# A change to a kernel

A Trainium2 kernel in Tile. Each change is traced through the code before it is run; then its result is given, and at the end why.

## The inputs

From the reference program:

~~~python
D_MODEL = 1024
BATCH = 1
SEQ = 2048
DEPTH = 1
DEC_BATCH = 8
DEC_SEQ = 1
PAST_LEN = 2048
PAGE_SIZE = 128
SSM_WIDTH = D_MODEL
SSM_GROUP = 16
SSM_GROUPS = SSM_WIDTH // SSM_GROUP
SSM_STATE = 64
SSM_CHUNK = 128
N_HEADS = 16
HEAD_DIM = D_MODEL // N_HEADS
N_KV_HEADS = 4
KV_GROUP = N_HEADS // N_KV_HEADS
ATTN_WIDTH = N_HEADS * HEAD_DIM
KV_WIDTH = N_KV_HEADS * HEAD_DIM
WINDOW = 128
ATTN_BLOCK = WINDOW
N_BUCKETS = 32
MAX_DISTANCE = WINDOW
NEG_INF = -1e30
LN_EPS = 1e-5
DEEPNORM_ALPHA = (2 * DEPTH) ** 0.25
DEEPNORM_BETA = (8 * DEPTH) ** -0.25
SPLITS = (SSM_WIDTH, SSM_WIDTH, ATTN_WIDTH, KV_WIDTH, KV_WIDTH, ATTN_WIDTH, D_MODEL, D_MODEL)
D_IN = SSM_WIDTH * 2 + ATTN_WIDTH * 2 + KV_WIDTH * 2 + D_MODEL * 2
kernel_name = "hybrid_s5_swa_gated_decoder_step"
~~~

The reference program's inputs, by name, type and shape:

~~~text
x_prompt: float32 [1, 2048, 1024]
x_sample: float32 [8, 1, 1024]
c_prompt: float32 [1, 1024]
c_sample: float32 [8, 1024]
state_ssm_re: float32 [1, 8, 64, 64]
state_ssm_im: float32 [1, 8, 64, 64]
cache_swa_k: float32 [1, 8, 128, 4, 64]
cache_swa_v: float32 [1, 8, 128, 4, 64]
w_ada: float32 [1, 1024, 3072]
b_ada: float32 [1, 3072]
w_in: float32 [1, 1024, 6656]
ssm_lambda_re: float32 [1, 64, 64]
ssm_lambda_im: float32 [1, 64, 64]
ssm_log_delta: float32 [1, 64]
ssm_b_re: float32 [1, 64, 64, 16]
ssm_b_im: float32 [1, 64, 64, 16]
ssm_c_re: float32 [1, 64, 16, 64]
ssm_c_im: float32 [1, 64, 16, 64]
ssm_d: float32 [1, 1024]
w_glu: float32 [1, 1024, 1024]
b_glu: float32 [1, 1024]
attn_sinks: float32 [1, 16]
rel_bias: float32 [32, 16]
w_branch_s: float32 [1, 1024, 1024]
w_branch_a: float32 [1, 1024, 1024]
w_out: float32 [1, 1024, 1024]
ln_g: float32 [1, 1024]
ln_b: float32 [1, 1024]
~~~

## The kernel

This version passes the check below. Parts that the changes do not touch are left out, as marked.

~~~python
import math
from contextlib import ExitStack
import numpy as np
import concourse.bass as bass
import concourse.tile as tile
from concourse import mybir
F32 = mybir.dt.float32
F32R = mybir.dt.float32r
I32 = mybir.dt.int32
AF = mybir.ActivationFunctionType
OP = mybir.AluOpType
AX = mybir.AxisListType
PSUM = bass.MemoryType.PSUM
DRAM = bass.MemoryType.DRAM
D = 1024
T = 2048
NS = 8
KT = 8
ORD = (0, 3, 1, 4, 2)
G = 64
# ... lines 21 to 31 left out
class Trunk:
    def __init__(self, tc, I, O):
        self.tc, self.nc, self.I, self.O = tc, tc.nc, I, O
    def pool(self, es, name, bufs=1, space=None):
        kw = {"space": space} if space is not None else {}
        return es.enter_context(self.tc.tile_pool(name=name, bufs=bufs, reuse_waits="tile", **kw))
    def split_w(self, parts, st=None):
# ... lines 39 to 43 left out
        hi = self.wp.tile([128, KT, 128], F32R, name="whi")
        lo = self.wp.tile([128, KT, 128], F32R, name="wlo")
        nc.scalar.copy(hi, st)
        nc.vector.tensor_tensor(lo, st, hi, op=OP.subtract)
# ... lines 48 to 52 left out
        ps = self.gp.tile([128, 512], F32, name="acc")
# ... lines 54 to 58 left out
    def chunk_k(self, ps, W, X, c, k):
        (hi, lo), (xh, xl), n = W, X[c], CH[c][1]
        for i, (w, x) in enumerate(((hi, xh), (hi, xl), (lo, xh))):
            self.nc.tensor.matmul(ps[:, :n], w[:, k, :], x[:, k, :], start=(k == 0 and i == 0), stop=(k == KT - 1 and i == 2))
    def products(self, jobs, X, nxt=None, tick=None, first=ORD):
        for i, (parts, evac, begin, end) in enumerate(jobs):
# ... lines 65 to 68 left out
            for ci, c in enumerate(ORD if i else first):
# ... lines 70 to 85 left out
    def phase_in(self):
        nc, I = self.nc, self.I
        es = self.es
        self.cp = self.pool(es, "const")
        self.wp = self.pool(es, "wts", 2)
        self.dp = self.pool(es, "scr", 1, DRAM)
        self.ev = self.pool(es, "ev", 2)
        self.xA = self.pool(es, "xA")
        self.tes = ExitStack()
        cp, dp = self.pool(self.tes, "constA"), self.dp
        self.ident = cp.tile([128, 128], F32, name="ident")
        self.cT = cp.tile([128, KT, 9], F32, name="cT")
        self.dT = cp.tile([16, G], F32, name="dT")
        self.qs = cp.tile([128, 8, NS], F32, name="qs")
        self.ks = cp.tile([128, 2, NS], F32, name="ks")
        self.zas = cp.tile([128, 8, NS], F32, name="zas")
# ... lines 102 to 106 left out
        self.vD = dp.tile([T + NS, 256], F32, name="vD")
        self.gateD = dp.tile([9, D], F32, name="gateD")
        self.biasD = dp.tile([16, 128 * 384], F32, name="biasD")
        for nm in ("zs", "gs", "ga", "ys", "pa", "m"):
            setattr(self, nm + "D", [dp.tile([128, T + NS], F32, name=f"{nm}D{i}") for i in range(8)])
        for nm in ("za", "oz"):
            setattr(self, nm + "P", [dp.tile([4, 128, T + NS], F32, name=f"{nm}P{i}") for i in range(2)])
            setattr(self, nm + "D", [getattr(self, nm + "P")[m // 4][m % 4] for m in range(8)])
# ... lines 115 to 120 left out
        with ExitStack() as pes:
            p = self.pool(pes, "p0")
            pp = self.pool(pes, "p0ps", 1, PSUM)
# ... lines 124 to 126 left out
            nc.sync.dma_start(self.ident, I["c_ident"])
# ... lines 128 to 130 left out
            pt = pp.tile([128, KT, 9], F32, name="tr", bufs=4)
            for k in range(KT):
                nc.tensor.transpose(pt[:, k, :], c9[:, k * 128:(k + 1) * 128], self.ident[:9, :9])
            nc.vector.tensor_copy(self.cT, pt)
            c32 = p.tile([128, KT, 32], F32, name="c32")
            nc.gpsimd.memset(c32, 0.0)
            nc.scalar.copy(c32[:, :, :9], pt)
            bn = p.tile([16, 128], F32, name="bn")
            nc.sync.dma_start(bn, I["b_ada"][0, :2 * D].rearrange("(k p) -> k p", p=128))
            pt = pp.tile([128, 16], F32, name="tr", bufs=4)
            nc.tensor.transpose(pt, bn, self.ident[:16, :16])
            bT = p.tile([128, 16], F32, name="bT")
            nc.vector.tensor_copy(bT, pt)
            b1 = p.tile([128, KT], F32, name="b1")
            nc.vector.tensor_scalar(b1, bT[:, KT:], 1.0, None, op0=OP.add)
            pm = pp.tile([128, 4, 128], F32, name="pm")
# ... lines 147 to 155 left out
            def ada(k):
                for q in range(KT):
                    for e in range(2):
                        n = 2 * e + q % 2
                        nc.tensor.matmul(pm[32 * n:32 * n + 32, k % 4], c32[:, q], was[k // 2][:, k % 2, e, q],
                                         start=(q < 2), stop=(q >= KT - 2), tile_position=(0, 32 * n))
                md = p.tile([128, 128], F32, name="md", bufs=2)
                nc.scalar.copy(md, pm[:, k % 4])
                pt = pp.tile([128, 4, 32], F32, name="tr", bufs=4)
                nc.tensor.transpose(pt, md, self.ident)
                for o, b, e in ((sh, bT, 0), (sc, b1, 1)):
                    nc.vector.tensor_copy(o[:, k], pt[:, 2 * e, :9])
                    nc.vector.scalar_tensor_tensor(o[:, k], pt[:, 2 * e + 1, :9], b[:, k:k + 1], o[:, k], op0=OP.add, op1=OP.add)
# ... lines 169 to 173 left out
            for ci, c in enumerate(ORD + (None,)):
                if c is not None:
                    o, n = CH[c]
                    xh = self.xA.tile([128, KT, n], F32R, name=f"hh{c}", tag=f"xh{n}", bufs=3 if n == 512 else 1)
                    xl = self.xA.tile([128, KT, n], F32R, name=f"hl{c}", tag=f"xl{n}", bufs=3 if n == 512 else 1)
# ... lines 179 to 198 left out
                for k in range(KT):
                    if c is not None:
                        while len(pts) <= min(k + (2 if ci == 0 else 0), KT - 1):
                            pt = pp.tile([128, 512], F32, name="tr", bufs=4)
                            for t in range(nt):
                                nc.tensor.transpose(pt[:, t * 128:(t + 1) * 128], xs[t][:, len(pts) * 128:(len(pts) + 1) * 128],
                                                    self.ident)
                            pts.append(pt)
                        pt = pts[k]
# ... lines 208 to 210 left out
                        nc.scalar.activation(xh[:, k, :m], pt[:, :m], AF.Identity, bias=sh[:, k, 0:1], scale=sc[:, k, 0:1])
                        if k in (2, 5):
                            nc.scalar.activation(h[:, :m], pt[:, :m], AF.Identity, bias=sh[:, k, 0:1], scale=sc[:, k, 0:1])
                        else:
                            nc.vector.tensor_scalar(h[:, :m], pt[:, :m], sc[:, k, 0:1], sh[:, k, 0:1], op0=OP.mult, op1=OP.add)
                        (nc.gpsimd if k in (0, 3, 6) else nc.vector).tensor_tensor(xl[:, k, :m], h[:, :m], xh[:, k, :m],
                                                                                  op=OP.subtract)
# ... lines 218 to 223 left out
                if ci == 1:
                    self.early = self.ev.tile([128, 512], F32, name="early", tag="ev")
                    nc.scalar.copy(self.early, acc1)
                if c == 4:
                    x = p.tile([8, D], F32, name="x", bufs=8)
                    nc.sync.dma_start(x, I["x_sample"].rearrange("b s d -> (b s) d"))
                    pt = pp.tile([128, KT, 8], F32, name="tr", bufs=4)
                    for k in range(KT):
                        nc.tensor.transpose(pt[:, k, :], x[:, k * 128:(k + 1) * 128], self.ident[:8, :8])
                    h = p.tile([128, KT, 8], F32, name="hs")
                    nc.vector.tensor_tensor(h, pt, sc[:, :, 1:9], op=OP.mult)
                    nc.vector.tensor_tensor(h, h, sh[:, :, 1:9], op=OP.add)
                    nc.vector.tensor_copy(xh[:, :, 256:264], h)
                    nc.vector.tensor_tensor(xl[:, :, 256:264], h, xh[:, :, 256:264], op=OP.subtract)
# ... lines 238 to 241 left out
    def _cmul(self, eng, o, a, b, t1, t2):
        (orr, oi), (ar, ai), (br, bi) = o, a, b
        tt = eng.tensor_tensor
        tt(t1, ar, br, op=OP.mult)
        tt(t2, ai, bi, op=OP.mult)
        tt(orr, t1, t2, op=OP.subtract)
        tt(t1, ar, bi, op=OP.mult)
        tt(t2, ai, br, op=OP.mult)
        tt(oi, t1, t2, op=OP.add)
    def _exp(self, p, out, x):
# ... lines 252 to 256 left out
        v.tensor_scalar(kf, xc, 1.4426950408889634, MG + 127.0, op0=OP.mult, op1=OP.add)
        ti = p.tile([128, G], I32, name="e_i")
        v.tensor_scalar(ti, kf.bitcast(I32), 23, None, op0=OP.logical_shift_left)
        v.tensor_scalar(kf, kf, MG + 127.0, None, op0=OP.subtract)
        r = p.tile([128, G], F32, name="e_r")
        v.scalar_tensor_tensor(r, kf, -0.693359375, xc, op0=OP.mult, op1=OP.add)
        v.scalar_tensor_tensor(r, kf, 2.12194440e-4, r, op0=OP.mult, op1=OP.add)
        co = [1.0 / math.factorial(i) for i in range(8)]
        v.tensor_scalar(xc, r, co[7], co[6], op0=OP.mult, op1=OP.add)
        for i in range(5, -1, -1):
            v.tensor_tensor(xc, xc, r, op=OP.mult)
            v.tensor_scalar(xc, xc, co[i], None, op0=OP.add)
        v.tensor_tensor(out, xc, ti.bitcast(F32), op=OP.mult)
    def ssm_prep(self):
        nc, tc, I = self.nc, self.tc, self.I
        v = nc.vector
        p, pq, pp = self.prp, self.prp, self.sps
# ... lines 274 to 287 left out
        pl = pp.tile([128, 2, G], F32, name="tr")
        for s in range(2):
            nc.tensor.transpose(pl[:, s, :], nat[:, s].rearrange("g s p -> g (s p)"), self.ident[:64, :64])
        lr, li = small("lr"), small("li")
        v.tensor_copy(lr, pl[:, 0])
        v.tensor_copy(li, pl[:, 1])
        yield
        self._exp(p, dt, dt)
        yield
# ... lines 297 to 299 left out
        yield
# ... lines 301 to 303 left out
        v.tensor_scalar(kf, th, 1.0 / (2 * math.pi), MG, op0=OP.mult, op1=OP.add)
        v.tensor_scalar(kf, kf, MG, None, op0=OP.subtract)
# ... lines 306 to 308 left out
        for cc in (c1, c2, c3):
            v.scalar_tensor_tensor(th, kf, -cc, th, op0=OP.mult, op1=OP.add)
        v.tensor_scalar(th, th, -math.pi, math.pi, op0=OP.max, op1=OP.min)
        sn, hf, cs = small("sn"), small("hf"), small("cs")
        nc.scalar.activation(sn, th, AF.Sin)
        nc.scalar.activation(hf, th, AF.Sin, scale=0.5)
        v.tensor_tensor(cs, hf, hf, op=OP.mult)
        v.tensor_scalar(cs, cs, -2.0, 1.0, op0=OP.mult, op1=OP.add)
        ar, ai = small("ar"), small("ai")
        v.tensor_tensor(ar, mag, cs, op=OP.mult)
        v.tensor_tensor(ai, mag, sn, op=OP.mult)
        yield
        t1, t2 = small("t1"), small("t2")
        nr, den = small("nr"), small("den")
        v.tensor_scalar(nr, ar, -1.0, None, op0=OP.add)
        v.tensor_tensor(den, lr, lr, op=OP.mult)
        v.tensor_tensor(t1, li, li, op=OP.mult)
        v.tensor_tensor(den, den, t1, op=OP.add)
        v.reciprocal(den, den)
        cr, ci = small("cr"), small("ci")
        v.tensor_tensor(t1, nr, lr, op=OP.mult)
        v.tensor_tensor(t2, ai, li, op=OP.mult)
        v.tensor_tensor(t1, t1, t2, op=OP.add)
        v.tensor_tensor(cr, t1, den, op=OP.mult)
        v.tensor_tensor(t1, ai, lr, op=OP.mult)
        v.tensor_tensor(t2, nr, li, op=OP.mult)
        v.tensor_tensor(t1, t1, t2, op=OP.subtract)
        v.tensor_tensor(ci, t1, den, op=OP.mult)
        crs, cis = signed("crs", cr, "dt"), signed("cis", ci, "lr")
        yield
# ... lines 339 to 342 left out
        e = (cs, sn)
        for i in range(3):
            n = (small(f"ec{i}", ("e_x", "hf", "nr")[i]), small(f"es{i}", ("e_r", "th", "den")[i]))
            self._cmul(v, n, e, e, t1, t2)
            e = n
        e8 = e
        for i in range(4):
            tg = (("e_x", "e_r"), ("hf", "th"), ("e_x", "e_r"), ("mag", "li"))[i]
            n = (small(f"fc{i}", tg[0]), small(f"fs{i}", tg[1]))
            self._cmul(v, n, e, e, t1, t2)
            e = n
        e128 = e
        yield
# ... lines 356 to 360 left out
        for k in range(2, 9):
            h = k // 2
            self._cmul(v, (pw[:, 0, k, :], pw[:, 1, k, :]), (pw[:, 0, h, :], pw[:, 1, h, :]),
                       (pw[:, 0, k - h, :], pw[:, 1, k - h, :]), t1, t2)
        yield
        hn = p.tile([64, NS, 2, 64], F32, name="hn", tag="pk", bufs=2)
        nc.sync.dma_start(hn[:, :, 0, :], I["state_ssm_re"][0].rearrange("b g p -> g b p"))
        nc.sync.dma_start(hn[:, :, 1, :], I["state_ssm_im"][0].rearrange("b g p -> g b p"))
        ph = pp.tile([128, NS, G], F32, name="tr")
        for b in range(NS):
            nc.tensor.transpose(ph[:, b, :], hn[:, b].rearrange("g s p -> g (s p)"), self.ident[:64, :64])
        hold = p.tile([128, G, NS], F32, name="hold")
        v.tensor_copy(hold, ph.rearrange("p b g -> p g b"))
        hs = p.tile([128, G, NS], F32, name="hs", tag="bn")
        v.tensor_scalar(hs[0:64], hold[64:128], -1.0, None, op0=OP.mult)
        v.tensor_copy(hs[64:128], hold[0:64])
        ah = p.tile([128, G, NS], F32, name="ah")
        v.tensor_tensor(ah, hold, ar[:, :, None].to_broadcast([128, G, NS]), op=OP.mult)
        v.tensor_tensor(hs, hs, ai[:, :, None].to_broadcast([128, G, NS]), op=OP.mult)
        v.tensor_tensor(ah, ah, hs, op=OP.add)
        yield
        dn = p.tile([64, 16], F32, name="dn")
        nc.sync.dma_start(dn, I["ssm_d"][0].rearrange("(g c) -> g c", c=16))
        pd = pp.tile([16, G], F32, name="tr")
        nc.tensor.transpose(pd, dn, self.ident[:64, :64])
# ... lines 386 to 389 left out
        yield
        def fetch(qd):
            gs = slice(qd * 16, qd * 16 + 16)
# ... lines 393 to 405 left out
        for qd in range(4):
            g0 = qd * 16
            gs = slice(g0, g0 + 16)
# ... lines 409 to 418 left out
            v.tensor_tensor(pk[:, :, oBB:oBB + 16], q1, q2, op=OP.add)
            v.tensor_tensor(q1, bn[:, 1], bc(crs), op=OP.mult)
            v.tensor_tensor(q2, bn[:, 0], bc(ci), op=OP.mult)
            v.tensor_tensor(pk[:, :, oBBs:oBBs + 16], q1, q2, op=OP.subtract)
            yield
            pc = pp.tile([128, 2, 2, 128], F32, name="tr")
            for s in range(2):
                for q in range(2):
                    nc.tensor.transpose(pc[:, s, q, :], cn[:, s, q, :], self.ident)
# ... lines 428 to 439 left out
            yield
            for oC, oS, e, first in ((oC1, oS1, e8, 1), (oC2, oS2, e128, 0)):
                if first:
# ... lines 443 to 449 left out
                lv = 1 if first else 2
                while lv < 16:
                    if first:
# ... lines 453 to 466 left out
                v.tensor_tensor(q1, q1, q2, op=OP.add)
                v.tensor_scalar(q1, q1, -0.5, 1.5, op0=OP.mult, op1=OP.add)
# ... lines 469 to 471 left out
                if not first:
                    v.tensor_scalar(pk[:, :, oN2:oN2 + 16], S, -1.0, None, op0=OP.mult)
                yield
            nc.sync.dma_start(self.packD[qd], pk)
            yield
    def u_job(self, up, m):
# ... lines 478 to 483 left out
        def evac(c, ps):
# ... lines 485 to 487 left out
            nc.scalar.copy(u[:, :, 8 + o // 8:8 + (o + n) // 8], ps[:, :n].rearrange("p (n j) -> p j n", j=8))
            if c == 4:
                nc.scalar.copy(u[:, 0, 0:8], ps[:, 256:264])
                nc.scalar.copy(u[:, 7, 264:272], ps[:, 256:264])
# ... lines 492 to 505 left out
    def kq_job(self, m):
        nc = self.nc
        def evac(c, ps):
            o, n = CH[c]
            z = self.ev.tile([128, 512], F32, name="kq", tag="ev")
            nc.scalar.copy(z[:, :n], ps[:, :n])
            n -= n % 256
            nc.scalar.dma_start((self.kD[m] if m < 2 else self.qD[(m - 2) // 4][(m - 2) % 4])[:, o:o + n], z[:, :n])
            if c == 4:
                nc.gpsimd.tensor_copy(self.ks[:, m, :] if m < 2 else self.qs[:, m - 2, :], z[:, 256:264])
            if c == 4 and m < 2:
                pt = self.sps.tile([128, 2, 128], F32, name="tr", bufs=1)
                nc.tensor.transpose(pt[:, 0], z[:, 128:256], self.ident)
                nc.tensor.transpose(pt[:8, 1], z[:, 256:264], self.ident)
                kn = self.ev.tile([128, 2, 128], F32, name="kn", tag="ev")
                nc.vector.tensor_copy(kn[:, 0], pt[:, 0])
                nc.vector.tensor_copy(kn[:8, 1], pt[:8, 1])
                ms = slice(m * 128, (m + 1) * 128)
                nc.sync.dma_start(self.O["pk"][0, 0].rearrange("w g d -> w (g d)")[:, ms], kn[:, 0])
                nc.sync.dma_start(self.O["sk"][0, :, 127].rearrange("b g d -> b (g d)")[:, ms], kn[:8, 1])
        w = self.I["w_in"][0]
        return (self.cols(w, K0 + m * 128) if m < 2 else self.cols(w, Q0 + (m - 2) * 128)), evac, None, None
    def raw_job(self, i):
        nc = self.nc
        c0, m, dst = self.rawq[i]
        def evac(c, ps):
            o, n = CH[c]
            z = self.ev.tile([128, 512], F32, name="zr", tag="ev")
            nc.scalar.copy(z[:, :n], ps[:, :n])
            nc.scalar.dma_start(dst[:, o:o + n], z[:, :n])
        return self.raw_parts(i), evac, None, None
    def raw_parts(self, i):
        c0, m, _ = self.rawq[i]
        return self.cols(self.I["w_in"][0], c0 + m * 128)
    def gate(self, p):
        nc, I = self.nc, self.I
# ... lines 542 to 548 left out
        for k in range(KT):
            w = p.tile([128, D], F32, name="wg")
            nc.sync.dma_start(w, wa[k * 128:(k + 1) * 128, 2 * D:])
            for n in range(4):
                nc.tensor.matmul(pg[32 * n:32 * n + 9], self.cT[:, k, :], w[:, n * 256:(n + 1) * 256],
                                 start=(k == 0), stop=(k == KT - 1), tile_position=(0, 32 * n))
            yield
        for n in range(4):
            r = slice(32 * n, 32 * n + 9)
            nc.vector.tensor_tensor(gr[r], gr[r], pg[r], op=OP.add)
            nc.sync.dma_start(self.gateD[:, n * 256:(n + 1) * 256], gr[r])
        yield
    def phase1(self, ues, up):
        nc, I = self.nc, self.I
        w = I["w_in"][0]
        with ExitStack() as ses:
            self.sps = self.pool(ses, "sp1", 2, PSUM)
            with ues, ExitStack() as es:
                self.prp = self.pool(es, "prep")
# ... lines 568 to 576 left out
                self.products(jobs, self.X, self.cols(w, ZA0), self.every(3, side), first=ORD[1:])
                for _ in side:
                    pass
            with ExitStack() as es:
                p = self.pool(es, "p1z", 2)
                side = self.gate(p)
                self.products([self.za_job(m) for m in range(2)], self.X, self.cols(w, ZA0 + 256), self.every(2, side))
                for _ in side:
                    pass
                self.v_proj(p)
        for nm, src in (("sk", "cache_swa_k"), ("sv", "cache_swa_v")):
            self.tc.keep_in_program_order(
                nc.sync.dma_start(self.O[nm][0, :, 0:127].rearrange("b w g d -> b w (g d)"),
                                  I[src][0, :, 1:128].rearrange("b w g d -> b w (g d)")))
    def v_proj(self, p):
        nc, I = self.nc, self.I
# ... lines 593 to 596 left out
        nc.scalar.copy(vh, st)
        nc.vector.tensor_tensor(vl, st, vh, op=OP.subtract)
        for c, (o, n) in enumerate(CH):
            xh, xl = self.X[c]
            for t in range((n + 127) // 128):
# ... lines 602 to 604 left out
                ts = slice(t * 128, t * 128 + mt)
                for k in range(KT):
                    for x, w in ((xh, vh), (xh, vl), (xl, vh)):
                        nc.tensor.matmul(ps[:mt, :256], x[:, k, ts], w[:, k, :], start=(i == 0), stop=(i == 23))
                        i += 1
                vt = self.ev.tile([128, 256], F32, name="vt", tag="ev")
                nc.scalar.copy(vt[:mt], ps[:mt, :256])
                if mt == 128:
                    nc.scalar.dma_start(self.vD[o + t * 128:o + t * 128 + 128], vt)
                else:
                    nc.scalar.dma_start(self.vD[T:T + NS], vt[:8])
                    nc.sync.dma_start(self.O["sv"][0, :, 127].rearrange("b g d -> b (g d)"), vt[:8])
        nc.sync.dma_start(self.O["pv"][0, 0].rearrange("w g d -> w (g d)"), self.vD[T - 128:T])
    @staticmethod
    def pipeline(units, stages, ii):
        n = len(units)
        for t in range(ii * (n - 1) + len(stages)):
            for u in range(n):
                s = t - ii * u
                if 0 <= s < len(stages):
                    stages[s](units[u])
            yield
    def ssm_pairs(self, p, pp, ii):
# ... lines 628 to 636 left out
        def load(s):
            pr = s["pr"]
            m, gl = divmod(2 * pr, 8)
            qd, gi = divmod(2 * pr, 16)
# ... lines 641 to 646 left out
        def b_mat(s):
# ... lines 648 to 654 left out
            v.tensor_tensor(bt, bt, b2, op=OP.add)
            rot_tables(s, 0)
        def rot_tables(s, g):
            pk = s["pk"]
            if g == 0:
                s["rot"] = p.tile([128, 2, 2, 256], F32, name="rot")
                s["cs"], s["sn"] = s["rot"][:, 0], s["rot"][:, 1]
# ... lines 662 to 665 left out
            def lo(o):
                return pk[:, g, None, None, o:o + 16].to_broadcast(B)
            ov = s["rot"][:, :, g].rearrange("p e (a b) -> p e a b", a=16)
            v.tensor_tensor(ov, up(oC2), lo(oC1), op=OP.mult)
            v.tensor_tensor(tm.rearrange("p e (a b) -> p e a b", a=16), up(oN2), lo(oS1), op=OP.mult)
            v.tensor_tensor(s["rot"][:, :, g], s["rot"][:, :, g], tm, op=OP.add)
        def c_mat(s):
            pk = s["pk"]
            ps = pp.tile([128, 2, 128], F32, name="tr", bufs=1)
            for g in range(2):
                nc.tensor.transpose(ps[:, g], s["bt"][:, g].rearrange("p c j -> p (c j)"), self.ident)
            s["bl"] = p.tile([128, 2, 128], F32, name="bl", bufs=1)
            nc.scalar.copy(s["bl"], ps)
# ... lines 679 to 684 left out
            v.tensor_tensor(ce, ce, c2, op=OP.add)
            rot_tables(s, 1)
        def t_mat(s):
            pr, pk, ce = s["pr"], s["pk"], s["ce"]
            ps = pp.tile([64, 128], F32, name="tr", bufs=1)
            dg = p.tile([64, 16], F32, name="dg", bufs=1)
            kt = p.tile([64, 128], F32, name="kt", tag="tm", bufs=1)
            for g in range(2):
                nc.tensor.matmul(ps[32 * g:32 * g + 32], pk[:, g, oBB:oBB + 32], ce[:, g, 0:8].rearrange("p k c -> p (k c)"),
                                 start=True, stop=True, tile_position=(0, 32 * g))
            for g in range(2):
                gq.tensor_tensor(dg[32 * g:32 * g + 16], self.ident[:16, :16],
                                 self.dT[:, 2 * pr + g:2 * pr + g + 1].to_broadcast([16, 16]), op=OP.mult)
            nc.scalar.copy(kt, ps)
            for g in range(2):
                r = slice(32 * g, 32 * g + 16)
                v.tensor_tensor(kt[r, 0:16], dg[r], ps[r, 0:16], op=OP.add)
            td = tD[pr % 2]
# ... lines 703 to 707 left out
        def x_in(s):
            pk, cs, sn = s["pk"], s["cs"], s["sn"]
            xp = pp.tile([128, 2, 512], F32, name="xp", bufs=1)
            for g in range(2):
                nc.tensor.matmul(xp[:, g, :264], s["bl"][:, g], s["u"][:, g, 8:272], start=True, stop=True)
            t1 = s["t1"] = p.tile([128, 2, 256], F32, name="t1", bufs=1)
# ... lines 714 to 716 left out
            v.tensor_tensor(t1, X, cs, op=OP.mult)
            v.tensor_tensor(t2[0:64], X[64:128], sn[64:128], op=OP.mult)
            v.tensor_tensor(t2[64:128], X[0:64], sn[0:64], op=OP.mult)
            pr = s["pr"]
            v.tensor_tensor(self.hnew[:, 2 * pr:2 * pr + 2], pk[:, :, oAH:oAH + 8], xp[:, :, 256:264], op=OP.add)
            v.tensor_tensor(t1, t1, t2, op=OP.add)
        def scan(s):
            pk, cs, sn, t1 = s["pk"], s["cs"], s["sn"], s["t1"]
            for g in range(2):
                v.tensor_tensor_scan(t1[:, g], pk[:, g, oR8:oR8 + 1].to_broadcast([128, 256]), t1[:, g], 0.0,
                                     op0=OP.mult, op1=OP.add)
# ... lines 728 to 731 left out
            v.tensor_tensor(t2[0:64], t1[64:128], sn[64:128], op=OP.mult)
            v.tensor_tensor(t2[64:128], t1[0:64], sn[0:64], op=OP.mult)
            v.tensor_tensor(t1, t1, cs, op=OP.mult)
            v.tensor_tensor(t2, t1, t2, op=OP.subtract)
            pr = s["pr"]
            gq.tensor_copy(self.sfin[:, 2 * pr:2 * pr + 2], S[:, :, 264])
        def y_out(s):
            m, gl = s["m"], s["gl"]
            yp = pp.tile([128, 2, 512], F32, name="yp", bufs=1)
# ... lines 741 to 748 left out
        def gap(s):
            pass
        stages = [load, gap, b_mat, c_mat, t_mat, x_in, gap, scan, gap, gap, gap, y_out]
        return self.pipeline([{"pr": i} for i in range(32)], stages, ii)
    def states_out(self, p, pp):
        nc, O = self.nc, self.O
        pt = pp.tile([64, 128], F32, name="tr", bufs=1)
        nc.tensor.transpose(pt, self.sfin, self.ident)
        st = p.tile([64, 128], F32, name="sfo", bufs=1)
        nc.vector.tensor_copy(st, pt)
        nc.sync.dma_start(O["pr"][0, 0], st[:, 0:64])
        nc.sync.dma_start(O["pi"][0, 0], st[:, 64:128])
        for h in range(2):
            pt = pp.tile([64, 4, 128], F32, name="tr", bufs=1)
            for b in range(4):
                nc.tensor.transpose(pt[:, b], self.hnew[:, :, h * 4 + b], self.ident)
            st = p.tile([64, 4, 128], F32, name="hno", bufs=1)
            nc.vector.tensor_copy(st, pt)
            nc.sync.dma_start(O["sr"][0, h * 4:h * 4 + 4].rearrange("b g p -> g b p"), st[:, :, 0:64])
            nc.sync.dma_start(O["si"][0, h * 4:h * 4 + 4].rearrange("b g p -> g b p"), st[:, :, 64:128])
    def phase2(self, n2, ii):
        self.rawq = [(ZS0, m, self.zsD[m]) for m in range(8)] + [(GS0, m, self.gsD[m]) for m in range(8)] + \
                    [(GA0, m, self.gaD[m]) for m in range(8)]
        with ExitStack() as es:
            pp = self.sps = self.pool(es, "sp2", 2, PSUM)
            p = self.pool(es, "p2", 2)
            self.hnew = p.tile([128, G, NS], F32, name="hnew", bufs=1)
            self.sfin = p.tile([128, G], F32, name="sfin", bufs=1)
            side = self.ssm_pairs(p, pp, ii)
            jobs = [self.za_job(m) for m in range(2, 8)] + [self.kq_job(m) for m in range(10)] + [self.raw_job(i) for i in range(n2)]
            self.products(jobs, self.X, self.raw_parts(n2), lambda: next(side, None))
            for _ in side:
                pass
            self.states_out(p, pp)
    def softmax(self, p, t1, mx, sk, nh, kw):
        nc = self.nc
        v = nc.vector
        v.tensor_reduce(mx, t1[:, :, kw], axis=AX.X, op=OP.max)
        v.tensor_tensor(mx, mx, sk, op=OP.max)
        nm = p.tile([128, nh], F32, name="nm")
        v.tensor_scalar(nm, mx, -1.0, None, op0=OP.mult)
        es = p.tile([128, nh], F32, name="es")
        v.tensor_tensor(es, sk, mx, op=OP.subtract)
        den = p.tile([128, nh], F32, name="den")
        for h in range(nh):
            nc.scalar.activation(t1[:, h, kw], t1[:, h, kw], AF.Exp, bias=nm[:, h:h + 1], accum_out=den[:, h:h + 1])
        nc.scalar.activation(es, es, AF.Exp)
        v.tensor_tensor(den, den, es, op=OP.add)
        v.reciprocal(den, den)
        for h in range(nh):
            v.tensor_scalar(t1[:, h, kw], t1[:, h, kw], den[:, h:h + 1], None, op0=OP.mult)
    def attn_setup(self, p, pp):
        nc, I = self.nc, self.I
        oh = p.tile([32, 129], F32, name="oh")
        nc.sync.dma_start(oh, I["c_onehot"])
        rb = p.tile([32, 16], F32, name="rb")
        nc.sync.dma_start(rb, I["rel_bias"])
        pr = pp.tile([16, 129], F32, name="pt", bufs=2)
# ... lines 807 to 813 stand in the diff
        pb = pp.tile([128, 129], F32, name="pt", bufs=2)
        nc.tensor.matmul(pb, rr.rearrange("b s h -> b (s h)"), oh, start=True, stop=True)
        t1 = p.tile([128, 1, 129], F32, name="t1s")
        nc.vector.tensor_copy(t1[:, 0], pb)
        yield
        kc = p.tile([128, NS, 256], F32, name="kc")
        vc = p.tile([128, NS, 256], F32, name="vc")
        nc.sync.dma_start(kc, I["cache_swa_k"][0].rearrange("b w g d -> w b (g d)"))
        nc.sync.dma_start(vc, I["cache_swa_v"][0].rearrange("b w g d -> w b (g d)"))
        vn = p.tile([1, NS, 256], F32, name="vn")
        nc.sync.dma_start(vn, self.vD[T:T + NS].rearrange("(o b) d -> o b d", o=1))
        sk = p.tile([128, 1], F32, name="sk")
        nc.sync.dma_start(sk, bass.AP(tensor=I["attn_sinks"].tensor, offset=I["attn_sinks"].offset,
                                      ap=[[0, NS], [1, 16], [1, 1]]))
        qm = p.tile([128, 2048], F32, name="qm")
        nc.gpsimd.memset(qm, 0.0)
        for m in range(8):
            P, g = m // 4, m % 4 // 2
            for s in range(2):
                o = P * 128 + 2 * m + s
                nc.gpsimd.tensor_copy(qm[g * 64:(g + 1) * 64, o:o + 7 * 272 + 1:272], self.qs[s * 64:(s + 1) * 64, m, :])
        yield
        ss = pp.tile([128, 129], F32, name="po", bufs=1)
        for b in range(NS):
            pk = pp.tile([128, 2, 128], F32, name="pt", bufs=2)
            for P in range(2):
                nc.tensor.transpose(pk[:, P], kc[:, b, P * 128:(P + 1) * 128], self.ident)
            kt = p.tile([128, 2, 129], F32, name="kts", bufs=2)
            nc.vector.tensor_copy(kt[:, :, 0:128], pk)
            nc.vector.tensor_copy(kt[:, :, 128], self.ks[:, :, b])
# ... lines 844 to 854 stand in the diff
        pT = p.tile([128, NS, 32], F32, name="pTs")
        pl = p.tile([1, NS, 32], F32, name="pls")
        nc.gpsimd.memset(pT, 0.0)
        nc.gpsimd.memset(pl, 0.0)
# ... lines 859 to 869 stand in the diff
        po = pp.tile([128, 2, 2, 128], F32, name="po", bufs=1)
        for i in range(2):
            for P in range(2):
                nc.tensor.transpose(po[:, i, P], so[:, i, P * 128:(P + 1) * 128], self.ident)
        yield
        oz = p.tile([128, 8, NS], F32, name="ozs")
        pv = po.rearrange("p i q (n h) -> p q h i n", n=4)
        for s in range(2):
            for P in range(2):
                for g in range(2):
                    hd = 8 * P + 4 * g + s
                    m = 4 * P + 2 * g
                    nc.scalar.copy(oz[s * 64:(s + 1) * 64, m:m + 2].rearrange("p a (i n) -> p a i n", i=2),
                                   pv[g * 64:(g + 1) * 64, P, hd:hd + 3:2])
        nc.vector.tensor_tensor(oz, oz, self.zas, op=OP.mult)
        for P in range(2):
            nc.scalar.dma_start(self.ozP[P][:, :, T:].rearrange("a p n -> p a n"), oz[:, 4 * P:4 * P + 4])
        yield
    def attn_blocks(self, p, pp, ii):
        nc, I = self.nc, self.I
        v = nc.vector
# ... lines 891 to 900 stand in the diff
        def load(s):
            P, blk = s["P"], s["blk"]
            ts = slice(128 * blk, 128 * blk + 128)
            if blk == 0:
                bias = cur["bias"] = p.tile([128, 8, 384], F32, name="bias", bufs=1)
                for i in range(4):
                    for e in range(2):
                        src = self.biasD[8 * P + 2 * i + e, 127:127 + 383 * 128].rearrange("(i l) -> i l", l=383)
                        nc.sync.dma_start(bias[:, 4 * e + i, 0:256], src[:, 0:256])
                        nc.sync.dma_start(bias[:, 4 * e + i, 256:384], src[:, 0:128])
            s["bias"] = cur["bias"]
            s["kw"] = slice(0, 256) if blk else slice(0, 128)
            s["hs"] = (0, 1) if blk else (0,)
            s["qf"] = p.tile([128, 4, 128], F32, name="qf", bufs=1)
            nc.sync.dma_start(s["qf"], self.qD[P][:, :, ts].rearrange("a p n -> p a n"))
# ... lines 916 to 926 stand in the diff
            q1 = p.tile([128, 4, 128], F32R, name="q1", bufs=1)
            nc.scalar.copy(q0[A], qf[A])
            v.tensor_tensor(q0[B], qf[A], q0[A], op=OP.subtract)
            nc.scalar.copy(q1[B], qf[B])
            v.tensor_tensor(q1[A], qf[B], q1[B], op=OP.subtract)
            s["q"] = (q0, q1)
# ... lines 933 to 987 stand in the diff
            pp = self.pool(es, "sp3", 2, PSUM)
            with ExitStack() as es2:
                p = self.pool(es2, "p3s")
                side = self.attn_setup(p, pp)
                self.products([self.raw_job(i) for i in range(n2, n2 + n3)], self.X, self.raw_parts(n2 + n3),
                              lambda: next(side, None))
                for _ in side:
                    pass
            with ExitStack() as es2:
                p = self.pool(es2, "p3", 2)
                side = self.attn_blocks(p, pp, ii)
                self.products([self.raw_job(i) for i in range(n2 + n3, 22)], self.X, self.raw_parts(22), lambda: next(side, None))
                for _ in side:
                    pass
    def turn(self, jobs, X, nxt, src, where):
        new = [None] * 5
        def load(c):
            new[c] = self.load_x(c, src, where[c])
        load(0)
        self.products(jobs[:1], X, jobs[1][0])
        parts, evac, begin, end = jobs[1]
        def last(c, ps):
            evac(c, ps)
            if c != 2:
                load({0: 1, 1: 2, 3: 3, 4: 4}[c])
        self.products([(parts, last, begin, end)], X, nxt)
        return new
    def load_x(self, c, src, where):
        nc = self.nc
        n = CH[c][1]
        pool = self.xA if where == "A" else self.xB
        b = 3 if where == "A" and n == 512 else 1
        hi = pool.tile([128, KT, n], F32R, name=f"xh{c}", tag=f"xh{n}", bufs=b)
        lo = pool.tile([128, KT, n], F32R, name=f"xl{c}", tag=f"xl{n}", bufs=b)
        parts = self.y_parts(n) if src == self.from_y else [(lambda a: a[:, :, :n],) * 2]
        for k in range(KT):
            if k % 2 == 0:
                if self.nxst == 1 and k % 4:
                    st = self.wp.tile([128, 2, 512], F32, name="xst", tag="wst", bufs=1)
                else:
                    st = self.st.tile([128, 2, 512], F32, name="xst", bufs=self.nxst)
            src(k, c, st[:, k % 2])
            if k % 2:
                for sv, xv in parts:
                    nc.scalar.copy(xv(hi[:, k - 1:k + 1]), sv(st))
                    nc.vector.tensor_tensor(xv(lo[:, k - 1:k + 1]), sv(st), xv(hi[:, k - 1:k + 1]), op=OP.subtract)
        return hi, lo
    def from_y(self, k, c, st):
        nc = self.nc
        o, n = CH[c]
        n -= n % 256
        nc.sync.dma_start(st[:, :n].rearrange("p (j n) -> p j n", j=8), self.yD[k][:, :, 8 + o // 8:8 + (o + n) // 8])
        if c == 4:
            nc.sync.dma_start(st[:, 256:264], self.yD[k][:, 0, 0:8])
    @staticmethod
    def y_parts(n):
        m = n - n % 256
        out = [(lambda a: a[:, :, :m].rearrange("p k (j n) -> p k n j", j=8),
# ... lines 1046 to 1059 left out
    def phase4(self):
        nc, I = self.nc, self.I
        v, gq = nc.vector, nc.gpsimd
        es = ExitStack()
        self.tes.close()
        self.xB = self.pool(self.es, "xB")
        self.st = self.pool(es, "st4", 2)
# ... lines 1067 to 1071 left out
        def glu(m):
            def evac(c, ps):
# ... lines 1074 to 1077 left out
                nc.scalar.activation(sg[:, :n], ps[:, :n], AF.Sigmoid, bias=bg[:, m:m + 1])
                nc.scalar.activation(zs[:, :n], z[:, :n], AF.Sigmoid)
                gq.tensor_tensor(zs[:, :n], zs[:, :n], z[:, :n], op=OP.mult)
                gq.tensor_tensor(z[:, :n], X[c][0][:, m], X[c][1][:, m], op=OP.add)
# ... lines 1082 to 1086 left out
        self.products(jobs[:6], X, jobs[6][0], first=(0, 3, 1, 2, 4))
# ... lines 1088 to 1100 left out
        def branch_s(m):
            def evac(c, ps):
# ... lines 1103 to 1108 left out
                gq.tensor_tensor(t[:, :n], t[:, :n], pa[:, :n], op=OP.add)
# ... lines 1110 to 1117 left out
        es.close()
        self.ges.close()
        self.phase5(Wo, X0)
    def w_out_half(self, h):
        nc = self.nc
        wo = self.I["w_out"][0]
        hi = self.xA.tile([128, KT, 512], F32R, name=f"woh{h}", tag="xh512", bufs=3)
        lo = self.xA.tile([128, KT, 512], F32R, name=f"wol{h}", tag="xl512", bufs=3)
        for q in range(4):
# ... lines 1127 to 1132 left out
            qs = slice(q * 128, (q + 1) * 128)
            nc.scalar.copy(hi[:, :, qs], st)
            nc.vector.tensor_tensor(lo[:, :, qs], st, hi[:, :, qs], op=OP.subtract)
        return hi, lo
    def phase5(self, Wo, X0):
        nc, I = self.nc, self.I
        v, gq = nc.vector, nc.gpsimd
        es = ExitStack()
        gp = self.pool(es, "gp5", 4, PSUM)
        p = self.st = self.pool(es, "st5", 2)
        self.nxst = 1
        def row(name, tag, src, n0=0, n=128):
# ... lines 1145 to 1160 left out
        for ci, c in enumerate(seq):
# ... lines 1162 to 1166 left out
            for t in range((n + 127) // 128):
# ... lines 1168 to 1180 left out
                if r0:
                    xs = self.ev.tile([128, KT, 64], F32R, name="xs", tag="ev")
                    for q in range(2):
                        nc.scalar.copy(xs[:, :, 32 * q:32 * q + 32], X[q][:, :, n - mt:n])
                for h in range(D // w):
                    i = 0
                    hs = slice(h * w, (h + 1) * w)
                    if r0:
                        ps = gp.tile([128, 512], F32, name="po")
# ... lines 1190 to 1195 left out
                        tb = self.ev.tile([32, 512], F32, name="tb", tag="ev")
                        nc.scalar.copy(tb, ps[32:64])
                        v.tensor_tensor(r[:32, hs], tb, ps[:32], op=OP.add)
                        v.tensor_tensor(r[:32, hs], r[:32, hs], gt[:32, hs], op=OP.mult)
                    else:
                        ps = gp.tile([128, 512], F32, name="po")
                        ts = slice(t * 128, t * 128 + mt)
                        ws = slice(h * w % 512, h * w % 512 + w)
                        for k in range(KT):
                            for a, b in ((0, 0), (0, 1), (1, 0)):
                                nc.tensor.matmul(ps[:, :w], X[a][:, k, ts], Wo[h * w // 512][b][:, k, ws], start=(i == 0), stop=(i == 23))
                                i += 1
                        v.tensor_tensor(r[:, hs], ps[:, :w], gt[:, hs], op=OP.mult)
                    v.scalar_tensor_tensor(r[:mt, hs], x[:mt, hs], ALPHA, r[:mt, hs], op0=OP.mult, op1=OP.add)
                    v.bn_stats(bs[:mt, h], r[:mt, hs])
# ... lines 1211 to 1213 left out
                v.tensor_scalar(rs[:mt], mv[:mt, 1:2], 1e-5, None, op0=OP.add)
                gq.tensor_tensor(rs[:mt], rs[:mt], mh[:mt], op=OP.pow)
                if last:
                    parts = [(slice(0, 384), v, v), (slice(768, D), gq, gq), (slice(384, 768), v, v)]
                else:
                    parts = [(slice(0, D), v, v if mt < 128 else gq)]
                for c_, e1, e2 in parts:
                    v.tensor_scalar(r[:mt, c_], r[:mt, c_], mv[:mt, 0:1], rs[:mt], op0=OP.subtract, op1=OP.mult)
                    e1.tensor_tensor(r[:mt, c_], r[:mt, c_], lg[:mt, c_], op=OP.mult)
                    e2.tensor_tensor(r[:mt, c_], r[:mt, c_], lb[:mt, c_], op=OP.add)
                    nc.sync.dma_start(ydst[:, c_], r[r0:mt, c_])
        es.close()
    def run(self):
        self.es = ExitStack()
        with self.es:
# ... lines 1229 to 1238 left out
_OUTS = [("y", (1, 2048, 1024)), ("ys", (8, 1, 1024)), ("pr", (1, 1, 64, 64)), ("pi", (1, 1, 64, 64)),
         ("pk", (1, 1, 128, 4, 64)), ("pv", (1, 1, 128, 4, 64)), ("sr", (1, 8, 64, 64)), ("si", (1, 8, 64, 64)),
         ("sk", (1, 8, 128, 4, 64)), ("sv", (1, 8, 128, 4, 64))]
# ... lines 1242 to 1245 left out
def kernel(**inputs):
# ... lines 1247 to 1251 left out
    arrays, I, O = {}, {}, {}
# ... lines 1253 to 1256 left out
        I[n] = nc.dram_tensor(f"in_{n}", a.shape, _mybir.dt.from_np(a.dtype), kind="ExternalInput").ap()
# ... lines 1258 to 1262 left out
    return tuple(r.results[0][f"out_{n}"] for n, _ in _OUTS)
~~~

## The check

Each version is built for the chip and then run in the instruction-level simulator with its race detector on. The run must end, and the outputs must be finite and agree with the reference within bounds. A version can fail by a data race, a semaphore race, a deadlock, NaN or inf, wrong values, a read of memory that it has not written, or a refusal by the build. The simulator fills memory that was never written with NaN and refuses most reads of bytes that still belong to an earlier tile. Tile gives a tile its slot at its first write; tiles of one tag take their slots in the order in which the code first writes them, while other ready work may be reordered; a deadlock over slots is found when the kernel is built.

## Change 1, to the kernel above

~~~diff
--- before.py
+++ after.py
@@ -807,7 +807,7 @@
         nc.tensor.matmul(pr, rb, oh, start=True, stop=True)
         fr = p.tile([16, 384], F32, name="fr")
         nc.vector.memset(fr, NEG)
-        nc.vector.tensor_copy(fr[:, 127:256], pr)
+        nc.vector.tensor_scalar(fr[:, 127:256], pr, 8.0, None, op0=OP.mult)
         nc.sync.dma_start(self.biasD.rearrange("h (r l) -> h r l", l=384), fr[:, None, :].to_broadcast([16, 128, 384]))
         rr = p.tile([32, NS, 16], F32, name="rr")
         nc.vector.tensor_copy(rr, rb[:, None, :].to_broadcast([32, NS, 16]))
@@ -844,11 +844,13 @@
             for P in range(2):
                 i = b * 2 + P
                 nc.tensor.matmul(ss, qm[:, i * 128:(i + 1) * 128], kt[:, P], start=(i == 0), stop=(i == 15))
-            yield
+            if b % 2:
+                yield
         nc.vector.scalar_tensor_tensor(t1[:, 0], ss, 0.125, t1[:, 0], op0=OP.mult, op1=OP.add)
         mx = p.tile([128, 1], F32, name="mxs")
         self.softmax(p, t1, mx, sk, 1, slice(0, 129))
-        yield
+        for _ in range(4):
+            yield
         pk = pp.tile([128, 2, 128], F32, name="pt", bufs=2)
         nc.tensor.transpose(pk[:, 0], t1[:, 0, 0:128], self.ident)
         nc.tensor.transpose(pk[0:1, 1], t1[:, 0, 128:129], self.ident)
@@ -859,11 +861,13 @@
         nc.vector.tensor_copy(pT[:, :, 0:16], pk[:, 0].rearrange("p (b h) -> p b h", b=NS))
         nc.vector.tensor_copy(pl[:, :, 0:16], pk[0:1, 1].rearrange("p (b h) -> p b h", b=NS))
         po = pp.tile([128, 2, 256], F32, name="po", bufs=1)
-        for b in range(NS):
-            i, n = divmod(b, 4)
-            r = slice(32 * n, 32 * n + 32)
-            nc.tensor.matmul(po[r, i], pT[:, b], vc[:, b], start=True, stop=False, tile_position=(0, 32 * n))
-            nc.tensor.matmul(po[r, i], pl[:, b], vn[:, b], start=False, stop=True, tile_position=(0, 32 * n))
+        yield
+        for i in range(2):
+            for pm, vm, first in ((pT, vc, True), (pl, vn, False)):
+                for n in range(4):
+                    b = 4 * i + n
+                    nc.tensor.matmul(po[32 * n:32 * n + 32, i], pm[:, b], vm[:, b], start=first, stop=not first,
+                                     tile_position=(0, 32 * n))
         so = p.tile([128, 2, 256], F32, name="so")
         nc.vector.tensor_copy(so, po)
         yield
@@ -891,10 +895,10 @@
         A, B = slice(0, 64), slice(64, 128)
         sn = p.tile([128, 16], F32, name="skn", bufs=1)
         nc.sync.dma_start(sn, bass.AP(tensor=I["attn_sinks"].tensor, offset=I["attn_sinks"].offset, ap=[[0, 128], [1, 16]]))
-        sk = p.tile([128, 16], F32, name="skb", bufs=1)
+        nsk = p.tile([128, 16], F32, name="skb", bufs=1)
         for P in range(2):
-            v.tensor_copy(sk[:, 8 * P:8 * P + 8].rearrange("p (s i) -> p s i", s=2),
-                          sn[:, 8 * P:8 * P + 8].rearrange("p (i s) -> p s i", s=2))
+            v.tensor_scalar(nsk[:, 8 * P:8 * P + 8].rearrange("p (s i) -> p s i", s=2),
+                            sn[:, 8 * P:8 * P + 8].rearrange("p (i s) -> p s i", s=2), -1.0, None, op0=OP.mult)
         kh = p.tile([128, 2, 256], F32R, name="kh", bufs=1)
         kl = p.tile([128, 2, 256], F32R, name="kl", bufs=1)
         cur = {}
@@ -916,11 +920,8 @@
             s["kf"] = p.tile([128, 2, 128], F32, name="kf", bufs=1)
             for h in range(2):
                 nc.sync.dma_start(s["kf"][h * 64:(h + 1) * 64], self.kD[P][:, ts].rearrange("(g d) n -> d g n", g=2))
-            vf = p.tile([128, 128], F32, name="vf", bufs=3)
-            nc.sync.dma_start(vf, self.vD[ts, P * 128:(P + 1) * 128])
-            old = cur.get("v")
-            s["v"] = (vf, old) if blk % 2 == 0 else (old, vf)
-            cur["v"] = vf
+            s["vf"] = p.tile([128, 2, 64], F32, name="vf", bufs=1)
+            nc.sync.dma_start(s["vf"], self.vD[ts, P * 128:(P + 1) * 128].rearrange("t (g d) -> t g d", g=2))
         def conv(s):
             qf, kf = s["qf"], s["kf"]
             q0 = p.tile([128, 4, 128], F32R, name="q0", bufs=1)
@@ -933,55 +934,79 @@
             h = slice(128 * (s["blk"] % 2), 128 * (s["blk"] % 2) + 128)
             nc.scalar.copy(kh[:, :, h], kf)
             v.tensor_tensor(kl[:, :, h], kf, kh[:, :, h], op=OP.subtract)
+            vs = p.tile([128, 2, 128], F32R, name="vs", bufs=3)
+            nc.scalar.copy(vs[:, :, 0:64], s["vf"])
+            v.tensor_tensor(vs[:, :, 64:128], s["vf"], vs[:, :, 0:64], op=OP.subtract)
+            old = cur.get("v")
+            s["v"] = (vs, old) if s["blk"] % 2 == 0 else (old, vs)
+            cur["v"] = vs
         def scores(s, e):
             kw, qs = s["kw"], s["q"][e]
             b0 = 0 if s["blk"] % 2 else 128
-            t1 = s["t", e] = p.tile([128, 4, 256], F32, name="t1", bufs=3)
+            t1 = s["t", e] = p.tile([128, 4, 256], F32, name="t1", bufs=2)
+            if e == 0:
+                s["nm"] = p.tile([128, 8], F32, name="nm")
             for g in range(2):
                 ps = pp.tile([128, 2, 256], F32, name="ps", bufs=2)
                 for a2 in range(2):
                     for i, kk in enumerate((kh, kl)):
                         nc.tensor.matmul(ps[:, a2, kw], qs[:, 2 * g + a2], kk[:, g, kw], start=(i == 0), stop=(i == 1))
-                hd = slice(4 * e + 2 * g, 4 * e + 2 * g + 2)
-                v.scalar_tensor_tensor(t1[:, 2 * g:2 * g + 2, kw], ps[:, :, kw], 0.125, s["bias"][:, hd, b0:b0 + kw.stop],
-                                       op0=OP.mult, op1=OP.add)
-        def soft(s, e):
-            mx = p.tile([128, 4], F32, name="mx")
-            g4 = 4 * (2 * s["P"] + e)
-            self.softmax(p, s["t", e], mx, sk[:, g4:g4 + 4], 4, s["kw"])
-        def trans(s, e):
+                for a2 in range(2):
+                    h = 4 * e + 2 * g + a2
+                    hs = 8 * s["P"] + h
+                    v.tensor_tensor_reduce(t1[:, 2 * g + a2, kw], ps[:, a2, kw], s["bias"][:, h, b0:b0 + kw.stop], -0.125,
+                                           nsk[:, hs:hs + 1], OP.add, OP.min, s["nm"][:, h:h + 1])
+        def soft(s):
+            kw, nm = s["kw"], s["nm"]
+            es = p.tile([128, 8], F32, name="es")
+            v.tensor_tensor(es, nm, nsk[:, 8 * s["P"]:8 * s["P"] + 8], op=OP.subtract)
+            den = p.tile([128, 8], F32, name="den")
+            nc.scalar.activation(es, es, AF.Exp)
+            for h in range(8):
+                t1 = s["t", h // 4][:, h % 4, kw]
+                nc.scalar.activation(t1, t1, AF.Exp, bias=nm[:, h:h + 1], scale=-1.0, accum_out=den[:, h:h + 1])
+            v.tensor_tensor(den, den, es, op=OP.add)
+            v.reciprocal(den, den)
+            for h in range(8):
+                t1 = s["t", h // 4][:, h % 4, kw]
+                v.tensor_scalar(t1, t1, den[:, h:h + 1], None, op0=OP.mult)
+        def trans(s, g):
             for h in s["hs"]:
                 pt = pp.tile([128, 4, 128], F32, name="pt", bufs=2)
                 for a in range(4):
-                    nc.tensor.transpose(pt[:, a], s["t", e][:, a, h * 128:(h + 1) * 128], self.ident)
-                s["pT", e, h] = p.tile([128, 4, 128], F32, name="pT", bufs=4)
-                nc.scalar.copy(s["pT", e, h], pt)
-        def pv(s):
-            s["po"] = pp.tile([128, 4, 128], F32, name="po", bufs=1)
-            s["z4"] = p.tile([128, 4, 128], F32, name="z4")
-            nc.sync.dma_start(s["z4"], self.zaP[s["P"]][:, :, s["blk"] * 128:(s["blk"] + 1) * 128].rearrange("a p n -> p a n"))
+                    nc.tensor.transpose(pt[:, a], s["t", a // 2][:, 2 * g + a % 2, h * 128:(h + 1) * 128], self.ident)
+                hi, lo = s["pT", h] = [p.tile([128, 4, 128], F32R, name=f"p{w}{h}", bufs=1) for w in "hl"]
+                nc.scalar.copy(hi, pt)
+                v.tensor_tensor(lo, pt, hi, op=OP.subtract)
+        def pv(s, g):
+            if g == 0:
+                s["z4"] = p.tile([128, 4, 128], F32, name="z4")
+                nc.sync.dma_start(s["z4"], self.zaP[s["P"]][:, :, s["blk"] * 128:(s["blk"] + 1) * 128].rearrange("a p n -> p a n"))
+                s["o4"] = p.tile([128, 4, 128], F32, name="o4")
+            po = pp.tile([128, 2, 2, 128], F32, name="po", bufs=1)
             hs = s["hs"]
-            for g in range(2):
-                a = slice(2 * g, 2 * g + 2)
-                for h in hs:
-                    for e in range(2):
-                        nc.tensor.matmul(s["po"][e * 64:(e + 1) * 64, a], s["v"][h][:, g * 64:(g + 1) * 64], s["pT", e, h][:, a],
-                                         start=(h == hs[0]), stop=(h == hs[-1]))
+            pr = po.rearrange("p e a q -> p (e a q)")
+            for h in hs:
+                for i, x in enumerate(s["pT", h]):
+                    nc.tensor.matmul(pr, s["v"][h][:, g], x.rearrange("p a q -> p (a q)"), start=(h == hs[0] and i == 0),
+                                     stop=(h == hs[-1] and i == 1))
+            tb = p.tile([64, 2, 2, 128], F32, name="tb", bufs=1)
+            nc.scalar.copy(tb, po[64:128])
+            for e in range(2):
+                v.tensor_tensor(s["o4"][64 * e:64 * e + 64, 2 * g:2 * g + 2], tb[:, e], po[0:64, e], op=OP.add)
         def out(s):
             P, blk = s["P"], s["blk"]
             ts = slice(blk * 128, (blk + 1) * 128)
-            o4 = p.tile([128, 4, 128], F32, name="o4")
-            nc.scalar.copy(o4, s["po"])
+            o4 = s["o4"]
             nc.gpsimd.tensor_tensor(o4, o4, s["z4"], op=OP.mult)
             nc.sync.dma_start(self.ozP[P][:, :, ts].rearrange("a p n -> p a n"), o4)
-        def s3(s):
-            scores(s, 1)
-            soft(s, 0)
-        def s7(s):
-            pv(s)
+        def s9(s):
+            pv(s, 1)
             out(s)
-        stages = [load, conv, lambda s: scores(s, 0), s3, lambda s: soft(s, 1), lambda s: trans(s, 0),
-                  lambda s: trans(s, 1), s7]
+        def gap(s):
+            pass
+        stages = [load, conv, lambda s: scores(s, 0), lambda s: scores(s, 1), soft, gap, lambda s: trans(s, 0),
+                  lambda s: pv(s, 0), lambda s: trans(s, 1), s9]
         return self.pipeline([{"P": P, "blk": b} for P in range(2) for b in range(16)], stages, ii)
     def phase3(self, n2, n3, ii):
         with ExitStack() as es:
~~~

### Trace

1. Hunks in order.
- H1: `fr[:, 127:256]` becomes 8·`pr`; feeds `biasD`.
- H2: fewer yields in the `ss` loop, four after `softmax`.
- H3: sample PV matmuls into `po` [128,2,256] (one bank) reordered, plus one yield.
- H4: `sk` becomes `nsk` = −sink.
- H5: `vf` [128,2,64], bufs=1.
- H6: new F32R `vs` (bufs=3), `t1` bufs 3→2, `nm`, `tensor_tensor_reduce`, new `soft`, `trans`/`pv` per g, tags `ph0, pl0, ph1, pl1` (bufs=1), `tb`, ten stages.

2. H1 with the new scores. The builder's semantics of `tensor_tensor_reduce` are not printed, and the Trainium skill does not say. Read by argument order: t1 = (ps + bias)·(−0.125), nm = min(nsk, min t1). With bias = 8b this is −(ps/8 + b), and nm = −max(score, sink). `Exp(scale=-1.0, bias=nm)` gives exp(score − max). `es = nm - nsk` = sink − max. The masked entries keep `NEG`, so t1 is 0.125·|NEG|, and the exponential is 0. The sample path takes its bias from `pb`, not `biasD`, and keeps its 0.125 factor. The algebra matches the old softmax. One PSUM input, `ps`, which is legal.

3. H2. Does moving yields break the `ss` group? `ss` holds tag "po"; the transposes go to "pt", and main products to "acc". Live tiles never share a bank, so the group's bits are untouched. Only interleaving changes.

4. H3. Can a `start=True` clear an open group? The Trainium skill, "PSUM — Partial Sum Buffer", states that first_mm clears the bits of the bank only on the quadrants written. i=0: four starts on quadrants 0..3, columns 0:256, then four `pl`/`vn` accumulates on the same quadrants; each finds its bits set. i=1: the starts clear the bank's bits again, after the i=0 groups stopped; data in columns 0:256 stays. b = 4i+n equals the old `divmod(b, 4)`. The same skill page says matmuls complete in program order, which fixes this sequence.

5. H4 index. `nsk` position within P is s·4+i for source 2i+s. `bias[:, 4 * e + i]` comes from head `8 * P + 2 * i + e`. New h = 4e+2g+a2, so i = 2g+a2, and `hs = 8P+h` picks the same head. All eight `nm` columns are written over e, g, a2 before `soft`.

6. `trans`/`pv` layout. `pt[:, a]` takes e = a//2, index 2g + a%2; `pr` columns are (e a q), 512 fp32, one bank. `s["v"][h][:, g]` is [128 keys, 128] with columns 0:64 hi and 64:128 lo, so rows 0:64 hold vhi·(phi+plo) and rows 64:128 vlo·(phi+plo). `tb[:, e] + po[0:64, e]` lands at `o4[64e:64e+64, 2g:2g+2]`, the old layout `[e*64.., a]`. Four writes cover `o4`. Both add inputs start at partition 0, one from PSUM. blk=0: `hs=(0,)`, `s["v"]=(vs, None)`, only index 0 read; start at i=0, stop at i=1. blk=1: `(old, vs)`, kh half 1 is the current block, which agrees. Unit 16 (P=1, blk=0) again reads only h=0. Both matmul operands are F32R tiles, as in `chunk_k`.

7. `vf` and `vs` slots. `vf(u)` is written at stage 0 and last read at stage 1, before the next load for any ii ≥ 1, since `pipeline` runs lower u first in a tick. `vs(u)` is last read by `pv(u+1, 1)` at tick ii(u+1)+9; `vs(u+3)` is written at ii(u+3)+1. This needs 2·ii ≥ 8, so ii ≥ 4.

8. `t1` slots. The value of `ii` is passed from `run`, whose lines are left out. Old code: bufs=3, t1(u,0) last read at stage 5, t1(u,1) at stage 6; the fourth tile t1(u+1,1), at ii+3, needs ii ≥ 2, and t1(u+2,0) at 2ii+2 ≥ 6. New code: bufs=2, and `trans(s, 1)` at stage 8 reads both `s["t", 0]` and `s["t", 1]` through `a // 2`. t1(u+1,0) is first written at tick ii+2 and needs a slot freed at tick 8. In code order that needs ii ≥ 6. The diff does not touch `run`, so ii keeps its old value.

9. If ii < 6, is the wait a cycle? Take ii = 4 or 5. The write of t1(1,0) waits for release of t1(0,0), which needs `trans(0,1)` transposes. Those need "pt" slots and nothing from unit 1's scores: pt(0,0,h) are freed by the hi/lo copies of stage 6. `ph/pl` of `trans(0,1)` need `pv(0,0)` done, which needs "po" (freed by unit −1, or free) and `vs(0)`. `o4`, `z4`, `nm`, `es`, `den` have two slots. The score matmuls of unit 1 fill the two "ps" slots and wait for the vector reduce; "ps" is used by nothing else in unit 0 after stage 3. Tile may reorder ready work, so the later-written `trans(0,1)` can run first. No tag ties unit 0's late stages behind unit 1's t1 write: for "pt", `trans(1,0)` at ii+6 is written after `trans(0,1)` at 8 when ii ≥ 2. So no cycle forms there.

10. Correction to step 7: for ii < 4 the `vs` wait is likewise resolved by reordering if no tag order conflicts. `s["pT", h]` lives in the unit's dict, so no cross-unit mix. Tag order for `ph0`: trans(u,0) at 6, trans(u,1) at 8, trans(u+1,0) at ii+6. With ii ≥ 2 the order is u0, u1, next; each waits for the `pv` between. For "po": pv(u,0) at 7, pv(u,1) at 9, pv(u+1,0) at ii+7, same order for ii ≥ 2. Only ii = 1 would put trans(u+1,0) before trans(u,1), while it needs t1(u+1), a cycle; step 8 gives ii ≥ 2 for the old code order.

11. Value hazard in `kh`/`kl` (bufs=1, follows code order). `scores(u,1)` at stage 3 must precede `conv(u+1)` at ii+1; stages 1 to 3 did not move, and ii ≥ 2 with lower u first satisfies it. `bias` for P=1 is a new tile waiting on unit 15's scores, unchanged.

12. Space per partition. `t1` 12288→8192 B; `pT` 4×2048 → four tags of 2048, equal; `vf` 1536→512; `vs` +3072; `tb` +2048; softmax scalars small. Net is 0 or a few bytes either way: −4096 −1024 +3072 +2048 = 0. PSUM: ps 2, pt 2, po 1 banks as before.

13. Neighbours. ScalarE `tb` copy and VectorE add read one `po` bank; the add depends on `tb`, so they are ordered. `hi` then `lo` read `pt` in the same dependent manner. `es` is exponentiated before the `den` add on VectorE, a tracked dependency.

14. Weighing. No fault is certain from the printed lines. The riskiest new access is the first write of t1(u+1,0) with two slots while `trans(s, 1)` still reads both; it closes because nothing `trans(u,1)` needs waits on unit u+1 under ii ≥ 2. The remaining risks are the unseen `ii` and the argument semantics of `tensor_tensor_reduce`. The forecast is a pass.

Verdict before the run: it passes the check (chance of passing: 66 in 100).

### Result

The version passed the check.

## Why change 1 passed

A near version failed with a data race:

~~~text
PsumBankConflict: PSUM bank conflict (core 0): PE WRITE(po_9484) and the earlier PE WRITE(po_9484) both use PSUM bank 5, partitions 0-31, and nothing orders them: the earlier instruction is PE instruction #5012 and engine PE is only synchronized with PE instructions through #5004. PSUM collision: two Tensor Engine matmuls from different row tiles (stationary operands at SBUF partitions 0 and 64, tiling mode 64x128) write the same PSUM bank quadrant (partitions 0-127 and 0-127) without ordering. The PE array runs different row tiles of one tiling mode concurrently; on trn2 this is NRT error 1004 (PSUM_COLLISION) at 4 or more fp32 columns per matmul and silently wrong sums at 1-2 columns.
[cut]
~~~

From that version to this one:

~~~diff
--- before.py
+++ after.py
@@ -987,14 +987,8 @@
             hs = s["hs"]
             pr = po.rearrange("p e a q -> p (e a q)")
-            ops = []
             for h in hs:
-                hi, lo = (x.rearrange("p a q -> p (a q)") for x in s["pT", h])
-                w = s["v"][h][:, g]
-                ks = [slice(0, 128)] if len(hs) == 2 else [slice(0, 64), slice(64, 128)]
-                hi = [(pr, w[k], hi[k]) for k in ks]
-                lo = [(pr[0:64], w[:, 0:64], lo)]
-                ops += hi[:1] + lo + hi[1:] if h == hs[0] else lo + hi
-            for i, (o, w, x) in enumerate(ops):
-                nc.tensor.matmul(o, w, x, start=(i == 0), stop=(i == len(ops) - 1))
+                for i, x in enumerate(s["pT", h]):
+                    nc.tensor.matmul(pr, s["v"][h][:, g], x.rearrange("p a q -> p (a q)"), start=(h == hs[0] and i == 0),
+                                     stop=(h == hs[-1] and i == 1))
             tb = p.tile([64, 2, 2, 128], F32, name="tb", bufs=1)
             nc.scalar.copy(tb, po[64:128])
~~~

The exposed place is the `pv` group, where up to four matmuls of 512 fp32 columns write one `po` bank on partitions 0-127. The line that keeps it right passes `s["v"][h][:, g]` and `x` whole. Every stationary operand starts at partition 0 with 128 key rows, so all the writes come from one row tile and PE queue order is enough.

The near version split K when `len(hs)` is 1, which is `blk == 0`: `ks = [slice(0, 64), slice(64, 128)]`. `w[0:64]` and `w[64:128]` then both wrote `pr`. That fits the message: stationary operands at partitions 0 and 64, mode 64x128, partitions 0-127 twice, tile `po_9484`. These are `hi[:1]` and `hi[1:]`, the only matmuls in the diff with 64-row stationary operands at partitions 0 and 64. The message reports nothing ordering them, although the full-K `lo` matmul stood between them.

The rule comes from the message and from the Trainium skill, "PSUM — Partial Sum Buffer", which agree. Different row tiles of one tiling mode must not write the same bank × quadrant without synchronisation, and at 4 or more columns trn2 raises error 1004. Completion in program order does not prevent that overlap.

The reordered sample matmuls all use `tile_position=(0, 32 * n)`, so they differ only in column tile. Neither version was run on a chip here.

The trace in hindsight. Step 7 is false as worded: "This needs 2·ii ≥ 8, so ii ≥ 4" holds only in code order, and step 10 withdraws it. Step 6 came closest to deciding it by noting that `s["v"][h][:, g]` is "[128 keys, 128]", but it never asked whether writers of `po` came from different row tiles. Step 4 cited program order without that limit; it holds there because every row position is 0. Step 14 ranked the `t1` slots as riskiest instead. Steps 7 to 11 rested on the left-out `ii`, and step 2 on a guessed argument order of `tensor_tensor_reduce` and the unprinted `NEG`. The pass settles these in the build and the simulator only: no slot deadlock at the actual `ii`, values within bounds, and enough space.

To carry over. When a change rewrites matmuls that write one PSUM bank, list each stationary operand's start partition and row count for every branch, including the first block. Two row tiles of one tiling mode writing the same bank × quadrant are not kept apart by PE queue order.
